# A change to a kernel

A Trainium2 kernel in Tile. Each change is traced through the code before it is run; then its result is given, and at the end why.

## The inputs

From the reference program:

~~~python
D_MODEL = 1024
BATCH = 1
SEQ = 512
DEPTH = 2
HEAD_DIM = 128
N_MEM_TOK = 256
MEM_HEADS = 4
MEM_W = MEM_HEADS * HEAD_DIM
A_GROUPS = ((128, 1), (512, 4), (2048, 16))
N_A_GROUPS = len(A_GROUPS)
A_HEADS = 8
A_W = A_HEADS * HEAD_DIM
B_Q_HEADS = 8
B_KV_HEADS = 2
B_GROUP = B_Q_HEADS // B_KV_HEADS
B_W = B_Q_HEADS * HEAD_DIM
B_KV_W = B_KV_HEADS * HEAD_DIM
MIX_W = A_W
BRANCH_W = MIX_W + MEM_W
IN_A = 3 * N_A_GROUPS * A_W + MEM_W + BRANCH_W
IN_B = B_W + 2 * B_KV_W + MEM_W + BRANCH_W
ROPE_THETA = 500000.0
ROT_DIM_A = HEAD_DIM // 4
AXIAL_THETA = 10000.0
GRID_W = 64
Q_BLOCK = 128
EPS = 1e-6
N_A = (DEPTH + 1) // 2
N_B = DEPTH // 2
kernel_name = 'hybrid_dilated_axial_gqa_encoder'
_drawn_inputs = setup_inputs
def setup_inputs(seed: int = 0) -> dict:
    key = jax.random.key(seed)
    ks = jax.random.split(key, 16)
    nrm = jax.random.normal
    f32 = jnp.float32
    return {
        'x': nrm(ks[0], (BATCH, SEQ, D_MODEL), f32),
        'mem': nrm(ks[1], (BATCH, N_MEM_TOK, D_MODEL), f32),
        'norm_g': 1.0 + 0.01 * nrm(ks[2], (DEPTH, D_MODEL), f32),
        'mem_norm_g': 1.0 + 0.01 * nrm(ks[3], (DEPTH, D_MODEL), f32),
        'w_mem_kv': nrm(ks[4], (DEPTH, D_MODEL, 2 * MEM_W), f32) * D_MODEL ** -0.5,
        'mem_qn_g': 1.0 + 0.01 * nrm(ks[5], (DEPTH, HEAD_DIM), f32),
        'mem_kn_g': 1.0 + 0.01 * nrm(ks[6], (DEPTH, HEAD_DIM), f32),
        'w_out': nrm(ks[7], (DEPTH, BRANCH_W, D_MODEL), f32) * BRANCH_W ** -0.5,
        'w_in_a': nrm(ks[8], (N_A, D_MODEL, IN_A), f32) * D_MODEL ** -0.5,
        'qn_a': 1.0 + 0.01 * nrm(ks[9], (N_A, N_A_GROUPS, HEAD_DIM), f32),
        'kn_a': 1.0 + 0.01 * nrm(ks[10], (N_A, N_A_GROUPS, HEAD_DIM), f32),
        'w_in_b': nrm(ks[11], (N_B, D_MODEL, IN_B), f32) * D_MODEL ** -0.5,
        'qn_b': 1.0 + 0.01 * nrm(ks[12], (N_B, HEAD_DIM), f32),
        'kn_b': 1.0 + 0.01 * nrm(ks[13], (N_B, HEAD_DIM), f32),
    }
def setup_inputs(seed=0):
    import zlib
    import numpy as np
    out = dict(_drawn_inputs(seed))
    spreads = {}
    factors = {'norm_g': 8.0,
     'mem_norm_g': 8.0,
     'mem_qn_g': 8.0,
     'mem_kn_g': 8.0,
     'qn_a': 8.0,
     'kn_a': 8.0,
     'qn_b': 8.0,
     'kn_b': 8.0}
    for name, (base, spread) in spreads.items():
        noise = np.random.default_rng([zlib.crc32(name.encode()), seed]).standard_normal(out[name].shape)
        drawn = base * np.exp(spread * noise) if base else spread * noise
        out[name] = __import__('jax').numpy.asarray(drawn.astype(out[name].dtype))
    for name, factor in factors.items():
        out[name] = (out[name] * factor).astype(out[name].dtype)
    return out
~~~

## The kernel

This version passes the check below. Parts that the changes do not touch are left out, as marked.

~~~python
import math
from contextlib import ExitStack
import numpy as np
import concourse.bass as bass
import concourse.tile as tile
from concourse import mybir
from concourse._compat import with_exitstack
F32 = mybir.dt.float32
F32R = mybir.dt.float32r
AF = mybir.ActivationFunctionType
ALU = mybir.AluOpType
AX = mybir.AxisListType
PSUM = bass.MemoryType.PSUM
DRAM = bass.MemoryType.DRAM
D, S, NM = 1024, 512, 256
EPS = 1e-6
QS = 128 ** -0.5
TCKW = {}
NBIG, NM4, NS2, SCRATCH = 7, 23, 14, 2048
RING, LEAD = 4, 2
BULK, ACTIVE, SET_AT, MEM_B, PREP_Y, PREP_B, HALF, SET_B = 2, 2, 15, 14, 1, 1, {"a": 3, "b": 3, "o": 0}, 12
MEM_STEP = 1, 1
MEM_D = 4
PAUSE = 2
# ... lines 25 to 30 stand in the diff
A_ORDER = "01234567mab"
PLAN = ["W2"] + ["T2"] * 2 + ["W1", "W2s"] + ["W2" if c.isdigit() else "W1" for c in A_ORDER[1:]] + ["W2"] + ["O1"] * 2 + ["T2b"] * 2 + ["W1bs", "W2c"] + ["W1b"] * 4 + ["W2b", "W1o"]
SEQ = [1, 2, 0] + list(range(3, len(PLAN)))
T4_AT = {4: 4}
T1_DMA = 17
SUM_AT = {"T1": 7, "T3": 10}
KEEP_C = {0: 14, 3: 14, 4: 12}
KEEP = {"T2": 8, "T2b": 6, "O1": 6, "W1": 9, "W2": 10, "W2s": 9, "W1bs": 9, "W2c": 9, "W1b": 7, "W2b": 9, "W1o": 7}
class Driver:
    def __init__(self):
        self.slot = 0
        self.urgent = []
        self.bulk = []
        self.after = []
# ... lines 45 to 48 left out
    def free(self):
        due = [t for t in self.banks if t[0] <= self.slot + 1]
        self.banks = [t for t in self.banks if t[0] > self.slot + 1]
        for _, gen in due:
# ... lines 53 to 86 left out
        self.after = []
# ... lines 88 to 94 left out
        self.after = []
    def drain(self):
        while self.urgent or self.bulk or self.first or self.banks:
# ... lines 98 to 100 left out
def trunk_kernel(ctx: ExitStack, tc: tile.TileContext, x, mem, wall, norm_g, mem_norm_g, gcol,
                 qn_a, kn_a, qn_b, kn_b, ident_d, mask_d, tab_a, tab_b, out):
    nc = tc.nc
    V, A, G, T = nc.vector, nc.scalar, nc.gpsimd, nc.tensor
# ... lines 105 to 112 left out
    def m4(dt=F32, name="m4"):
        return pool.tile([128, 1024], dt, tag="m4", name=name, bufs=NM4)
    def s2(dt=F32, name="s2"):
        return pool.tile([128, 512], dt, tag="s2", name=name, bufs=NS2)
    def pj(name="pj"):
        return psum.tile([128, 512], F32, tag="pj", name=name, bufs=4)
    def at(name="at"):
        return psum.tile([128, 512], F32, tag="at", name=name, bufs=4)
    def sm(n, name):
        return small.tile([128, n], F32, tag="sm%d" % n, name=name)
    def split(hi, lo, src, act=True):
        if act:
            A.copy(hi, src)
        else:
            V.tensor_copy(hi, src)
        V.tensor_tensor(lo, src, hi.bitcast(F32), ALU.subtract)
    def mm3(o, lh, ll, rh, rl, start, stop):
        T.matmul(o, lh, rh, start=start, stop=False, skip_group_check=True)
        T.matmul(o, lh, rl, start=False, stop=False, skip_group_check=True)
        T.matmul(o, ll, rh, start=False, stop=stop, skip_group_check=True)
    def mm_early(o, a, b, c, d, start):
        T.matmul(o, a, b, start=start, stop=False, skip_group_check=True)
        T.matmul(o, c, d, start=False, stop=False, skip_group_check=True)
    def mm_late(o, a, b, stop):
        T.matmul(o, a, b, start=False, stop=stop, skip_group_check=True)
# ... lines 138 to 142 left out
    class Weights:
        def __init__(self):
            self.items, self.last, self.need, self.allocs, self.sums = [], [], [], [], []
            self.users, self.kinds = {}, []
            g = 0
            for c in SEQ:
                kind, d = PLAN[c], sum(pieces(k) for k in PLAN[:c])
                base = len(self.items)
                if kind in GROUPS:
                    units, nb = GROUPS[kind]
                    if kind == "O1":
                        n = PLAN[c - 1] == "O1"
                        for x in range(2):
                            self.items.append((c, "P", x))
                            self.last.append(g + 5)
                            self.allocs.append(((c, "P", x), d + x, kind))
# ... lines 159 to 162 left out
                    for u in range(units):
                        for x in (2 * u, 2 * u + 1):
                            self.items.append((c, "P", x))
                            self.last.append(g + (u + 1) * nb - 1)
                            self.allocs.append(((c, "P", x), d, kind))
# ... lines 168 to 171 left out
                else:
                    n = 1 if kind in ("W1", "W1b", "W1bs", "W1o") else 2
                    at = {k: [d + i * n + x for x in range(n)] for i, k in enumerate(("11", "21", "12", "22") if kind == "W1o" else ("21", "11", "12", "22"))}
                    if kind == "W2c":
                        at = {k: [(d + 4 * (k[1] == "1") + o, w, x) for x in range(n)] for k, o, w in (("21", 0, 3), ("11", 1, 1), ("12", 1, 1), ("22", 0, 3))}
                    self.allocs += [((c, k, x), at[q][x], kind) for k, q in LOADS for x in range(n)]
                    for k in ORDER[:5] + ("T4", "T3") if kind == "W1o" else ORDER:
                        for x in range(n):
                            self.items.append((c, k, x))
                            self.last.append(g)
                            self.need.append(len(self.items))
                            if k[0] == "T":
                                self.sums.append(((c, k, x), at["11" if k == "T1" else "22"][x]))
# ... lines 185 to 188 left out
            assert sum(pieces(k) for k in PLAN) == wall.shape[0]
            self.g = -1
            self.live = 0
            self.tile, self.load_at, self.at, self.lo_at = {}, {}, {}, {}
            self.n_hi = self.n_lo = self.taken = 0
            self.op, self.hi_at = [], []
        def use(self, key):
            if key[1] == "T4":
                key = (key[0], "21", key[2])
            self.users[key] -= 1
            if not self.users[key]:
                self.live -= 1
        def load(self, queue, t, d, **how):
            if isinstance(d, tuple):
                d, w, x = d
# ... lines 204 to 211 stand in the diff
                self.tile[key] = m4(name="wl")
# ... lines 213 to 219 stand in the diff
            for n, (key, d) in enumerate(self.sums[:8]):
                if want and key != want:
                    continue
                c, k, x = key
                if not c and not force and self.g < SUM_AT.get(k, 0):
                    break
                if k == "T1" and c >= T1_DMA:
                    if not self.ripe(self.load_at, key, force):
                        continue
                    self.load(G, self.tile[key], d, accum_op=ALU.add)
                elif k == "T1":
                    if not (self.ripe(self.load_at, key, force, 4 if c in KEEP_C else None) and self.ripe(self.at, (c, "11", x), force)):
                        continue
                    V.tensor_tensor(self.tile[key], self.tile[key], self.tile[c, "11", x], ALU.add)
                    self.use((c, "11", x))
                elif k == "T2":
                    if not (self.ripe(self.load_at, key, force) and self.ripe(self.at, (c, "T1", x), force, 1 if c < T1_DMA else None)):
                        continue
                    G.dma_start(self.tile[key], self.tile[c, "T1", x], accum_op=ALU.add)
                    self.use((c, "T1", x))
                elif k == "T3":
                    if not self.ripe(self.load_at, key, force):
                        continue
                    self.load(G, self.tile[key], d, accum_op=ALU.add)
                else:
                    if not (self.ripe(self.lo_at, (c, "21", x), force, 1) and self.ripe(self.at, (c, "T2", x), force, T4_AT.get(c))):
                        continue
                    self.tile[key] = self.tile[c, "21", x]
                    G.dma_start(self.tile[key], self.tile[c, "T2", x], accum_op=ALU.add)
                    self.use((c, "T2", x))
                self.at[key] = self.g
# ... lines 251 to 256 stand in the diff
                return False
            if i >= RING and self.last[i - RING] > self.g - (not force and self.items[i - RING][1] != "P"):
                return False
# ... lines 260 to 266 stand in the diff
        def lo(self):
            i = self.n_lo
# ... lines 269 to 275 stand in the diff
            while self.n_lo < n:
                if self.n_hi == self.n_lo:
                    key = self.items[self.n_hi]
                    if key not in self.at:
                        self.dma()
                    while key not in self.at:
                        assert self.sum(True, key) or self.sum(True), (self.g, key)
                    assert self.hi(True), (self.g, key)
                self.lo()
        def advance(self):
            self.g += 1
            for _ in range(1 if self.kinds[self.g] == "W1bs" else 2):
                if self.n_lo < self.n_hi and self.hi_at[self.n_lo] < self.g:
                    self.lo()
            self.sum()
            if self.hi():
                self.hi()
            self.dma()
# ... lines 294 to 299 left out
    W = Weights()
    def chunk(units, nb, group, evac):
        ps = [None] * nb
        for u in range(units):
            w = []
            for h, l in (W.take(), W.take()):
                w += [(h[:, k * 512:(k + 1) * 512], l[:, k * 512:(k + 1) * 512]) for k in range(2)]
            for b in range(nb):
# ... lines 308 to 313 left out
                W.advance()
# ... lines 315 to 317 left out
    def s_chunk(n, act, ev, tokens=True, pre=None, half=False, soon=False, tight=False, place=None, pairs=False, K=4, tail=None):
        units, per = n // 256, 1024 // n
        bank, snap = [None, None, None], {}
        def keep(name, u, b):
            t = snap[name, u] = place({"z": "11", "s5": "22", "s2": "12", "s3": "21"}[name], u) if place else s2(name="sn")
            A.copy(t, b)
# ... lines 324 to 330 left out
        def diff(u):
            if (u, "22") not in snap:
                c = snap[u, "22"] = snap["s5", u]
                V.tensor_tensor(c, c, snap["s3", u], ALU.subtract)
        def add(q, name, u, b):
# ... lines 336 to 341 left out
            V.tensor_tensor(t, b, t, ALU.subtract if q == "12" else ALU.add)
# ... lines 343 to 345 left out
        after = ((keep, "z"), (add, "11", "z"), (keep, "s5"), (keep, "s2"), (add, "12", "s2"), (keep, "s3"), (add, "21", "s3"))
        def mid(u, b):
            t = snap["21", u] = s2(name="sn")
# ... lines 349 to 352 left out
        for i, (a, s, fresh) in enumerate(PRODUCTS[:5] + (("22", 2, True), ("S3", 1, False)) if tail else PRODUCTS):
            while a not in act:
                drv.tick()
            if fresh:
                bank[s] = [(at if s == 2 else pj)() for _ in range(units)]
            for x in range(K // per):
                wh, wo = [t.rearrange("p (c k e) -> p k c e", c=2, e=256) if pairs else t.rearrange("p (k c) -> p k c", c=n) for t in W.take()]
                ah, al = act[a][:, 0], act[a][:, 1]
                def regions():
                    for b in range(2):
                        o = bank[s][b] if units == 2 else bank[s][0][:, b * 256:(b + 1) * 256]
                        for k in range(per):
                            yield b, k, x * per + k, slice(b * 128, (b + 1) * 128), o
                if tail and i == 6:
                    for b, c in ((0, slice(0, 512)), (1, slice(0, 512))):
                        o, ts = bank[s][b][:, c], slice(b * 128, (b + 1) * 128)
                        for k in range(per):
                            mm_early(o, ah[:, k, ts], wh[:, k, c], al[:, k, ts], wh[:, k, c], False)
                        for k in range(per):
                            mm_late(o, ah[:, k, ts], wo[:, k, c], k == per - 1)
                        while ("21", 1) not in snap:
# ... lines 374 to 376 left out
                    continue
                for b, k, kk, bs, o in regions():
# ... lines 379 to 382 left out
                    st = fresh and kk == 0 and (units == 2 or b == 0)
                    if tokens:
                        mm_early(o, ah[:, kk, bs], wh[:, k], al[:, kk, bs], wh[:, k], st)
                    else:
                        mm_early(o, wh[:, k, bs], ah[:, kk], wh[:, k, bs], al[:, kk], st)
                for b, k, kk, bs, o in regions():
                    if tokens:
                        mm_late(o, ah[:, kk, bs], wo[:, k], kk == K - 1)
                    else:
                        mm_late(o, wo[:, k, bs], ah[:, kk], kk == K - 1)
                drv.free()
                W.advance()
# ... lines 395 to 397 left out
                        d = 2 if f is keep or tight and i == 1 else 2 + u + (units == 1 and i == 6 and not soon)
                        drv.release(f(*arg, u, bank[s][u]), d)
                drv.tick()
    def rstd_of(ss, n):
        r = sm(n, "rstd")
        e = sm(n, "mse")
        G.tensor_scalar(e, ss, EPS, None, ALU.add)
        G.tensor_tensor(r, e, half[:, 0:n], ALU.pow)
        return r
    ident = pool.tile([128, 128], F32, name="ident")
    gc = pool.tile([128, 10], F32, name="gc")
    gk = pool.tile([128, 3], F32, name="gk")
    tabs = pool.tile([128, 2048], F32, tag="tabs", name="tabs", bufs=1)
    mask = tabs[:, 0:512]
# ... lines 412 to 420 stand in the diff
            per = 1024 // n
            self.tiles = [[m4(F32R, "act").rearrange("p (k t) -> p k t", k=per) for _ in range(8 // per)] for _ in range(2)]
            self.part = [[t[:, k] for t in ts for k in range(per)] for ts in self.tiles]
            self.per = per
        def block(self, part, j, cs):
            return self.tiles[part][4 * j // self.per][:, 4 * j % self.per:4 * j % self.per + 4, cs]
    def norm_1(xb, both=False):
        ss = sm(2, "ss")
        for j in range(2):
            jk = s2(name="sq")
            if both and j:
                V.tensor_tensor_reduce(jk, xb[j], xb[j], 1.0 / 1024.0, 0.0, ALU.mult, ALU.add, ss[:, j:j + 1])
            else:
                A.activation(jk, xb[j], AF.Square, scale=1.0 / 32.0, accum_out=ss[:, j:j + 1])
# ... lines 435 to 437 left out
    def norm_2(xb, r, row, js=(0, 1)):
        for j in js:
            V.scalar_tensor_tensor(xb[j], xb[j], r, row[j], ALU.mult, ALU.mult)
    def turn4(src, hi, lo, mid=None):
        p = at("xT")
        for k in range(4):
            T.transpose(p[:, k * 128:(k + 1) * 128], src[:, k * 128:(k + 1) * 128], ident)
        p = p.rearrange("p (k t) -> p k t", k=4)
        if mid:
            mid()
        if hi is not None:
            split(hi, lo, p)
        return p
    def norm_3(xb, dst, c0, j):
        cs = slice(c0, c0 + 128)
        turn4(xb[j], dst.block(0, j, cs), dst.block(1, j, cs))
    def nat(b):
        return lambda act, p, k: act.part[p][k][:, b * 128:(b + 1) * 128]
    NAT = [nat(b) for b in range(4)]
    def proj_t(act, sels, evac, mid=None):
        def group(w, u, b, p):
            for k in range(4):
                kk = 4 * u + k
                mm_early(p, sels[b](act, 0, kk), w[k][0], sels[b](act, 1, kk), w[k][0], kk == 0)
            if mid:
                mid(u, b)
            for k in range(4):
                kk = 4 * u + k
                mm_late(p, sels[b](act, 0, kk), w[k][1], kk == 7)
        chunk(2, len(sels), group, evac)
    part = {}
    full = {}
    def whole(k, c):
        full[k, c] = s2(name="f" + k).rearrange("p (k t) -> p k t", k=4)
        return full[k, c]
    def slot(H, k, c):
        if c == 0:
            part[k] = big(F32R, "h" + k).rearrange("p (a k t) -> p a k t", a=2, k=4)
        else:
            H[k] = part[k]
        cs = slice(c * 128, (c + 1) * 128)
        return part[k][:, 0, :, cs], part[k][:, 1, :, cs]
    def first_t(H, top, c):
        ps = [(k, turn4(top[j], *slot(H, k, c))) for k, j in (("12", 1), ("11", 0))]
        for k, p in ps:
            A.copy(whole(k, c), p)
    def diffs_t(H, low, c):
        f22 = whole("22", c)
        A.copy(f22, turn4(low[1], None, None))
        p = turn4(low[0], None, None)
        yield 1
        s1, s3 = whole("S1", c), whole("S3", c)
        V.tensor_tensor(s1, p, f22, ALU.subtract)
        V.tensor_tensor(s3, full["11", c], p, ALU.subtract)
        split(*slot(H, "S1", c), s1)
    def rest_t(H, c, ds, spread=False):
        def put(k, f):
            hi, lo = slot(H, k, c)
            A.copy(hi, f)
            (drv.soon if spread and c and k == "S2" else drv.late)(lambda: V.tensor_tensor(lo, f, hi.bitcast(F32), ALU.subtract))
        s1, s2_, s4, s3, f22 = [full.pop((k, c)) for k in ("S1", "11", "12", "S3", "22")]
        V.tensor_tensor(s2_, s1, s2_, ALU.subtract)
        if not spread:
            V.tensor_tensor(s4, s4, s2_, ALU.add)
        put("S2", s2_)
        if spread:
# ... lines 504 to 514 left out
    def head_sq(p, n=4, by=QS):
        ss = sm(n, "hss")
        for j in range(n):
            jk = small.tile([128, 128], F32, tag="junk", name="junk", bufs=2)
            A.activation(jk, p[:, j * 128:(j + 1) * 128], AF.Square, scale=by, accum_out=ss[:, j:j + 1])
        return rstd_of(ss, n)
    def head_mul(p, r, n=4, dst=None):
        xn = (s2(name="xn") if dst is None else dst).rearrange("p (a b) -> p a b", b=128)
        V.tensor_tensor(xn[:, 0:n], p.rearrange("p (a b) -> p a b", b=128)[:, 0:n],
                        r[:, 0:n, None].to_broadcast([128, n, 128]), ALU.mult)
        return xn
    def transpose4(xn, n=4):
        p = at("qT")
        for j in range(n):
            T.transpose(p[:, j * 128:(j + 1) * 128], xn[:, j, :], ident)
# ... lines 530 to 534 left out
    def row_load(name, src):
        t = m4(name="row")
# ... lines 537 to 539 left out
    def mem_norm(layer):
        row_load("m", mem_norm_g[layer:layer + 1, :])
        t = [m4(name="m") for _ in range(2)]
        for b in range(2):
            nc.sync.dma_start(t[b], mem[b * 128:(b + 1) * 128])
# ... lines 545 to 549 left out
        M = Act(NM)
        for b in range(2):
            for j in range(2):
                norm_3(t[b], M, b * 128, j)
            yield 1
        Ms[layer] = M
    def put_norm(q, gain, hi, lo, wait=0):
        drv.late(lambda: A.activation(hi, q, AF.Copy, scale=gain))
        if wait:
            yield wait
        drv.soon(lambda: V.scalar_tensor_tensor(lo, q, gain, hi.bitcast(F32), ALU.mult, ALU.subtract))
        yield 1
    def mem_kv(layer, M, mid=None):
        kt_ = [m4(F32R, "kmT").rearrange("p (h t) -> p h t", h=4) for _ in range(2)]
        vt_ = [m4(F32R, "vm").rearrange("p (b e) -> p b e", b=2) for _ in range(2)]
        raw = None if layer else m4(name="vr")
        def ev_k(b, p):
            r = head_sq(p) if layer else head_sq(p, by=rm[:, 2 + b:3 + b])
            def rest():
                if not layer:
                    G.tensor_scalar(r, r, rm[:, b:b + 1], None, ALU.mult)
# ... lines 571 to 573 left out
                cs = slice(b * 128, (b + 1) * 128)
                yield from put_norm(q, gk_m[layer], kt_[0][:, :, cs], kt_[1][:, :, cs], LO_K[layer])
            drv.release(rest(), 2)
            yield 1
        def ev_v(b, p):
            t = s2(name="vr") if layer else raw[:, b * 512:b * 512 + 512]
            A.activation(t, p, AF.Copy, scale=0.5 if layer else rm[:, 4 + b:5 + b])
            yield HI_V[layer]
            A.copy(vt_[0][:, b], t)
            yield LO_V[layer]
            V.tensor_tensor(vt_[1][:, b], t, vt_[0][:, b].bitcast(F32), ALU.subtract)
            yield 1
        proj_t(M, NAT[:2], ev_k, mid)
        proj_t(M, NAT[:2], ev_v)
        return kt_, vt_
    def pipeline(n, *stages, ready=None, step=1):
        last = max(k for k, _, _ in stages)
        for t in range(n + last):
            while ready and t < n and not ready(t):
# ... lines 593 to 600 left out
    def mem_attn(qm, km, vm, put, step):
        sc, pr, pts, tp, oo = {}, {}, {}, {}, {}
        def score(i):
            h, b2 = divmod(i, 2)
            sp = sc[i] = at("sm").rearrange("p (b k) -> p b k", b=2)
            for j in range(2):
                cs = slice((2 * b2 + j) * 128, (2 * b2 + j + 1) * 128)
                mm3(sp[:, j, :], qm[h // 2][0][:, h % 2, cs], qm[h // 2][1][:, h % 2, cs], km[0][:, h, :], km[1][:, h, :], True, True)
        def top(i):
            pr[i] = (sm(2, "nmm"), sm(2, "denm"), sm(2, "rdm"), s2(name="pm").rearrange("p (b k) -> p b k", b=2))
            V.tensor_reduce(pr[i][0], sc[i], axis=AX.X, op=ALU.max, negate=True)
        def exps(i):
            nm, den, rd, pp = pr[i]
            sp = sc.pop(i)
            for j in range(2):
                A.activation(pp[:, j], sp[:, j], AF.Exp, bias=nm[:, j:j + 1], accum_out=den[:, j:j + 1])
        def recip(i):
            V.reciprocal(pr[i][2], pr[i][1])
        def scale(i):
            _, _, rd, pp = pr[i]
            for j in range(2):
                A.activation(pp[:, j], pp[:, j], AF.Copy, scale=rd[:, j:j + 1])
        def turn(i):
            pp = pr.pop(i)[3]
            pt2 = m4(F32R, "pmT").rearrange("p (a k q) -> p a k q", a=2, k=2)
# ... lines 626 to 630 left out
        def hi(i):
            A.copy(pts[i][0], tp[i])
        def lo(i):
# ... lines 634 to 652 left out
    def out_rest(ys, acc, done, evac):
# ... lines 654 to 660 left out
        for bs in ((0, 1), (2, 3)):
            for n in range(2):
                if len(ws) == n:
                    ws.append([])
                    for h, l in (W.take(), W.take()):
                        ws[n] += [(h[:, k * 512:(k + 1) * 512], l[:, k * 512:(k + 1) * 512]) for k in range(2)]
                w = ws[n]
                for b in bs:
                    cs = slice(b * 128, (b + 1) * 128)
                    while any(y is None for y in ys):
                        drv.tick()
                    p = pj()
                    for k in range(4):
                        mm_early(p, ys[k][0][:, cs], w[k][0], ys[k][0][:, cs], w[k][1], k == 0)
                    for k in range(4):
                        mm_late(p, ys[k][1][:, cs], w[k][0], k == 3)
                    drv.free()
                    drv.release(ev(n, b, p), 2)
                    W.advance()
                    drv.tick()
    def gates(od, o_done, o_here, direct, forms=False):
        ys, yf, y_done, YW = [None] * 4, [None, None], set(), {}
        def gate(H, first, g, half=False):
            yt = None if forms else [[m4(F32R, "y").rearrange("p (h t) -> p h t", h=2) for _ in range(2)] for _ in range(2)] if g == 2 else None
            if g < 2:
                yf[g] = [m4(name="yf") for _ in range(2)]
            def ev(q, u, t):
                i, j = int(q[0]) - 1, int(q[1]) - 1
                h0, ts = first + 2 * j, slice(i * 256, (i + 1) * 256)
                hs, got = (h0, h0 + 1), {}
                tv = t.rearrange("p (h t) -> p h t", h=2)
                def load():
                    if "o" not in got and all(h in o_done for h in hs):
                        o = got["o"] = s2(name="og")
                        nc.sync.dma_start(o.rearrange("p (h t) -> p h t", h=2), od[h0:h0 + 2, :, ts].rearrange("h p t -> p h t"))
                        got[h0] = got[h0 + 1] = o.rearrange("p (h t) -> p h t", h=2)
                    for n, h in enumerate(hs):
                        if h in got:
                            continue
                        if h in o_here:
                            got[h] = o_here[h][:, None, ts].to_broadcast([128, 2, 256])
                        elif h in o_done and (hs[1 - n] in direct):
                            o = s2(name="og")[:, 0:256]
                            nc.sync.dma_start(o, od[h, :, ts])
                            got[h] = o[:, None, :].to_broadcast([128, 2, 256])
                def times(dst):
                    if "o" in got:
                        V.tensor_tensor(dst, t, got["o"], ALU.mult)
                    else:
                        dv = dst.rearrange("p (h t) -> p h t", h=2)
                        for n, h in enumerate(hs):
                            V.tensor_tensor(dv[:, n], tv[:, n], got[h][:, n], ALU.mult)
                load()
                th = s2(name="th")
                A.activation(th, t, AF.Tanh, scale=0.5)
                yield 1
                V.scalar_tensor_tensor(t, th, 1.0, t, ALU.add, ALU.mult)
                yield 1
                if not all(h in got for h in hs):
                    load()
                    while not all(h in got for h in hs):
                        yield 1
                        load()
                    if not all(h in o_here for h in hs):
                        yield 1
                if g < 2:
                    times(yf[g][j][:, i * 512:(i + 1) * 512])
                    y_done.add((g, i, j))
                    return
                times(t)
# ... lines 731 to 734 left out
                A.copy(yt[j][0][:, :, ts], tv)
                yield 1
                V.tensor_tensor(yt[j][1][:, :, ts], tv, yt[j][0][:, :, ts].bitcast(F32), ALU.subtract)
# ... lines 738 to 742 left out
        def prep_y():
            def wait(*gi):
                while not {(g, i, j) for g, i in gi for j in range(2)} <= y_done:
                    yield 1
            def put(k, src):
                t = big(F32R, "y" + k)
                for j in range(2):
                    js = slice(j * 512, (j + 1) * 512)
                    lo = t[:, 1024 + j * 512:1024 + (j + 1) * 512]
                    A.copy(t[:, js], src[j])
                    V.tensor_tensor(lo, src[j], t[:, js].bitcast(F32), ALU.subtract)
                YW[k] = t.rearrange("p (a k t) -> p a k t", a=2, k=4)
            while None in yf:
# ... lines 756 to 764 left out
            s1 = [s2(name="ys") for _ in range(2)]
            for j in range(2):
                V.tensor_tensor(s1[j], a21[j], a22[j], ALU.subtract)
# ... lines 768 to 770 left out
            for j in range(2):
                V.tensor_tensor(s1[j], s1[j], a11[j], ALU.subtract)
# ... lines 773 to 780 left out
            for j in range(2):
                V.tensor_tensor(a21[j], a11[j], a21[j], ALU.subtract)
# ... lines 783 to 787 left out
        def prep_l():
            def put(k, src):
                t = m4(F32R, "yl" + k)
                drv.late(lambda: A.copy(t[:, 0:512], src))
                drv.soon(lambda: V.tensor_tensor(t[:, 512:1024], src, t[:, 0:512].bitcast(F32), ALU.subtract))
                YL[k] = t.rearrange("p (a k t) -> p a k t", a=2, k=2)
            while ys[2] is None:
# ... lines 795 to 797 left out
            while ys[0] is None:
# ... lines 799 to 801 left out
            while ys[1] is None or ys[3] is None:
                yield 1
            a11, a21, a12, a22 = ys
            s1, s2_ = s2(name="yl"), s2(name="yl")
            V.tensor_tensor(s1, a21, a22, ALU.subtract)
            put("S1", s1)
            yield 1
            V.tensor_tensor(s2_, s1, a11, ALU.subtract)
# ... lines 810 to 816 left out
            V.tensor_tensor(a21, a11, a21, ALU.subtract)
            put("S3", a21)
        return gate, prep_y, YW, (prep_l, YL) if forms else ys
    def out_proj(YW, ys, src, evac, tiles, half=False, last=None):
# ... lines 821 to 839 left out
        def ev_l(q, u, t):
            b, n = 2 * (int(q[0]) - 1) + u, int(q[1]) - 1
            while (n, b) not in done:
# ... lines 843 to 845 left out
        def sum_11(u, z, p):
            t = s2(name="sn")
            A.copy(t, p)
# ... lines 849 to 855 left out
            if name == "z":
                G.dma_start(acc[b][n], t, accum_op=ALU.add)
            else:
                V.tensor_tensor(t, t, acc[b][n], ALU.add)
        def sum_21(u, t, p):
            assert (0, 2 + u) in done
            V.tensor_tensor(t, p, acc[2 + u][0], ALU.add)
        def final(u, t, t22, p, c):
            V.tensor_tensor(t[:, c], p, t[:, c], ALU.add)
            last(0, 2 + u, t, c)
            V.tensor_tensor(t22[:, c], t22[:, c], p, ALU.subtract)
            last(1, 2 + u, t22, c)
        s_chunk(512, YL, ev_l, tight=True, K=2, tail=(sum_kept, sum_21, final, sum_11))
    xv = x.rearrange("(p c) d -> c p d", c=4)
# ... lines 870 to 891 stand in the diff
    def prep():
        n = {}
        for c in range(5):
            if c < 4:
                n[c] = norm_1(xb[c], c == 2)
            if c:
                norm_2(xb[c - 1], n[c - 1], rows["x"])
            if 1 < c < 4:
                first_t(H, xb[c - 2], c - 2)
            yield 1
        def forms(c):
            yield from diffs_t(H, xb[2 + c], c)
            yield 3
            yield from rest_t(H, c, (2, 2, 2))
        drv.spawn(forms(1), 1)
        yield from forms(0)
    def setup():
        nc.sync.dma_start(mask, mask_d)
        nc.sync.dma_start(tabA, tab_a.rearrange("p (b c d) -> p b c d", b=2, c=4))
        nc.sync.dma_start(grA[:, 0:3], qn_a[0:1, :, 0:32].to_broadcast([128, 3, 32]))
        nc.sync.dma_start(grA[:, 3:6], kn_a[0:1, :, 0:32].to_broadcast([128, 3, 32]))
        yield 4
        V.tensor_tensor(gk, gc[:, 0:3], gc[:, 3:6], ALU.mult)
        V.tensor_scalar(gk, gk, QS, None, ALU.mult)
        V.tensor_scalar(gc[:, 6:8], gc[:, 6:8], QS, None, ALU.mult)
        V.memset(gk[0:32, :], 1.0)
        V.tensor_scalar(grA[:, 0:3], grA[:, 0:3], QS, None, ALU.mult)
        yield 6
        for cs_ in range(2):
# ... lines 921 to 938 stand in the diff
        e = sm(1, "mse")
        G.tensor_tensor(e, ss[b][:, 0:1], ss[b][:, 1:2], ALU.add)
# ... lines 941 to 965 stand in the diff
            W.hi(True)
# ... lines 967 to 973 stand in the diff
    v0w = v0d.rearrange("(p c) d -> c p d", c=4)
    def ev_v0(q, u, t):
        i, j = int(q[0]) - 1, int(q[1]) - 1
        nc.sync.dma_start(v0w[2 * i + u][:, j * 512:(j + 1) * 512], t)
        yield 1
    km, vm = mem_kv(0, M, ahead)
    s_chunk(512, H, ev_v0, tight=True)
    od = dram.tile([12, 128, S], F32, name="od", bufs=1)
    o_done, o_here = set(), {}
    def put_od(i, t=None):
        if t is None:
            return s2(name="o")
        if i in DIRECT:
            o_here[i] = t
# ... lines 988 to 990 left out
    qm = [[m4(F32R, "qm").rearrange("p (h t) -> p h t", h=2) for _ in range(2)] for _ in range(2)]
    seen = [0]
    def ev_qm(q, u, t):
# ... lines 994 to 998 left out
        p = at("qT")
        for n in range(4):
            T.transpose(p[:, n * 128:(n + 1) * 128], t[:, (n % 2 * 2 + n // 2) * 128:(n % 2 * 2 + n // 2 + 1) * 128], ident)
        p = p.rearrange("p (h t) -> p h t", h=2)
        hi, lo = [v[:, :, i * 256:(i + 1) * 256] for v in qm[j]]
        yield from put_norm(p, gq_m[0], hi, lo)
        seen[0] += 1
    s_chunk(256, H, ev_qm)
    def mem_a():
        while seen[0] < 4:
            yield 1
        yield from mem_attn(qm, km, vm, lambda h, t=None: put_od(8 + h, t), MEM_STEP[0])
    drv.later(mem_a())
    def head_chunk(h):
        qk0 = m4(name="qk0").rearrange("p (a t) -> p a t", a=2)
        qs = m4(name="qs").rearrange("p (a t) -> p a t", a=2)
        ks = m4(name="ks").rearrange("p (a t) -> p a t", a=2)
        v12 = m4(name="v12").rearrange("p (b a e) -> p b a e", b=4, a=2)
        n_done = [0]
        def ev(q, u, t):
# ... lines 1019 to 1022 left out
            if j:
                A.copy(v12[:, b], t[:, 256:512].rearrange("p (a e) -> p a e", a=2))
# ... lines 1025 to 1028 left out
            G.tensor_tensor(ta[:, 0:n], xn[:, 0:n, 0:32], ropeA[:, 0, b, s0:s0 + n], ALU.mult)
            G.tensor_tensor(tb_[:, 0:n], xn[:, 0:n, 0:32], ropeA[:, 1, b, s0:s0 + n], ALU.mult)
            yield Y[1]
            V.tensor_tensor(xn[:, 0:n, 0:16], ta[:, 0:n, 0:16], tb_[:, 0:n, 16:32], ALU.subtract)
# ... lines 1033 to 1035 left out
            cs = slice(b * 128, (b + 1) * 128)
            def put():
                if j:
                    A.activation(ks[:, 0, cs], p[:, 0], AF.Copy, scale=gk[:, 1:2])
                    V.tensor_scalar(ks[:, 1, cs], p[:, 1], gk[:, 2:3], None, ALU.mult)
                else:
                    A.copy(qs[:, :, cs], p[:, 1:3])
                    A.copy(qk0[:, 0].rearrange("p (a c) -> p c a", c=4)[:, b], p[:, 0])
                    V.tensor_scalar(qk0[:, 1].rearrange("p (a c) -> p c a", c=4)[:, b], p[:, 3], gk[:, 0:1], None, ALU.mult)
# ... lines 1045 to 1049 left out
    def attn_a(h, qk0, qs, ks, v12, n_done):
        while n_done[0] < 8:
            yield 1
        st = small.tile([128, 2, 2, 4], F32, tag="st", name="st", bufs=2)
        prob = [m4(name="p").rearrange("p (b k) -> p b k", b=4) for _ in range(2)]
        todo = []
        def exps():
            for o, b, c0, c1 in todo:
                A.activation(prob[o][:, b, c0:c1], prob[o][:, b, c0:c1], AF.Exp, bias=st[:, o, 0, b:b + 1],
                             scale=-1.0, accum_out=st[:, o, 1, b:b + 1])
# ... lines 1060 to 1062 left out
        for o in range(2):
            new = []
            for b2 in range(2):
                sp = at("sa").rearrange("p (b k) -> p b k", b=2)
                mine = []
                for i in range(2):
                    b = 2 * b2 + i
                    cs = slice(b * 128, (b + 1) * 128)
                    if o == 0:
                        lo, hi = max(0, 128 * b - 64), min(S, 128 * b + 192)
                        c0 = lo - (128 * b - 64)
                        c1 = c0 + hi - lo
                        T.matmul(sp[:, i, c0:c1], qk0[:, 0, cs], qk0[:, 1, lo:hi], start=True, stop=True, skip_group_check=True)
                    else:
                        c0, c1 = 0, 256
                        for gg in range(2):
                            T.matmul(sp[:, i, gg * 128:(gg + 1) * 128], qs[:, gg, cs], ks[:, gg, cs],
                                     start=True, stop=True, skip_group_check=True)
# ... lines 1081 to 1093 left out
        def load_v0():
            v0 = s2(name="v0").rearrange("p (b e) -> p b e", b=4)
            hs = slice(h * 128, (h + 1) * 128)
# ... lines 1097 to 1118 left out
        V.tensor_tensor(d[:, 0], nm, own[:, :, 0], ALU.subtract)
        V.tensor_tensor(d[:, 1], nm, oth_[:, :, 0], ALU.subtract)
        e = small.tile([128, 2, 8], F32, tag="e", name="e", bufs=2)
        drv.soon(lambda: A.activation(e, d, AF.Exp))
# ... lines 1123 to 1125 left out
        V.tensor_tensor(w[:, 0], e[:, 0], own[:, :, 1], ALU.mult)
        V.tensor_tensor(w[:, 1], e[:, 1], oth_[:, :, 1], ALU.mult)
# ... lines 1128 to 1132 left out
        V.tensor_tensor(c.rearrange("p o b -> p (o b)"), e[:, 0], rd, ALU.mult)
        if h == 7:
            V.tensor_scalar(c, c, 0.5, None, ALU.mult)
# ... lines 1136 to 1138 left out
        def scale(o):
            for b in range(4):
                c0, c1 = (64 if o == 0 and b == 0 else 0), (192 if o == 0 and b == 3 else 256)
                pb = prob[o][:, b, c0:c1]
                if h == 7:
                    A.activation(pb, pb, AF.Copy, scale=c[:, o, b:b + 1])
                else:
                    V.tensor_scalar(pb, pb, c[:, o, b:b + 1], 0.5, ALU.mult, ALU.mult)
        def turn(o):
            if o:
                parts = [[(b, k) for b in range(4)] for k in range(2)]
                pts[o] = m4(name="pT").rearrange("p (k t) -> p k t", k=2)
            else:
                parts = [[(0, 0), (3, 1), (0, 1), (1, 0)], [(1, 1), (2, 0), (2, 1), (3, 0)]]
                pts[o] = [m4(F32R, "pT") for _ in range(2)]
            for i, part in enumerate(parts):
                pt = at("pt")
                for n, (b, k) in enumerate(part):
                    T.transpose(pt[:, n * 128:(n + 1) * 128], prob[o][:, b, k * 128:(k + 1) * 128], ident)
                def copy(pt=pt, i=i):
                    if o:
                        (V.tensor_copy if i else A.copy)(pts[o][:, i], pt)
                    else:
                        js = slice(i * 512, (i + 1) * 512)
                        split(pts[0][0][:, js], pts[0][1][:, js], pt)
                drv.late(copy)
        def split_v0():
            v = [s2(F32R, "v0").rearrange("p (b e) -> p b e", b=4) for _ in range(2)]
            split(v[0], v[1], v0)
            return v
        def pv(o):
            oo = at("oo")
            if o:
                for b in range(4):
                    cs = slice(b * 128, (b + 1) * 128)
                    for k in range(2):
                        T.matmul(oo[:, cs], v12[:, b, k], pts[o][:, k, cs], start=(k == 0), stop=(k == 1), skip_group_check=True)
            else:
                vh, vl = v0s
                for m in range(4):
                    ms = slice(m * 256, (m + 1) * 256)
# ... lines 1180 to 1227 left out
    ropeB = pool.tile([128, 2048], F32, tag="tabs", name="tabs", bufs=1).rearrange("p (a c b e) -> p a c b e", a=2, c=2, b=4)
# ... lines 1229 to 1263 left out
    def ev_qmb(q, u, t):
# ... lines 1265 to 1270 left out
        hi, lo = [v[:, :, i * 256:(i + 1) * 256] for v in qm_b[j]]
# ... lines 1272 to 1277 left out
        yield from mem_attn(qm_b, km, vm, lambda h, t=None: put_ob(8 + h, t), MEM_STEP[1])
# ... lines 1279 to 1305 left out
    def ev_qkv(q, u, t):
        i, j = int(q[0]) - 1, int(q[1]) - 1
        b = 2 * i + u
        cs = slice(b * 128, (b + 1) * 128)
        if j:
            hi, lo = [v[:, b] for v in vb]
# ... lines 1312 to 1315 left out
        else:
            cs = slice(u * 128, (u + 1) * 128)
            yield from ev_rot(t, 0, (b, 1), *[v[i][:, :, cs] for v in qs_b[0]], YB[0])
            q_done.update((0, b, j) for j in range(2))
    def attn_b():
        sc, pr, pts, tp, rs, oo = {}, {}, {}, {}, {}, {}
        def score(i):
            h, b = divmod(i, 4)
            qh, ql = qs_b[h // 4]
            cs = slice(b % 2 * 128, (b % 2 + 1) * 128)
# ... lines 1326 to 1335 left out
        def scale(i):
            _, _, rd, pp = pr[i]
# ... lines 1338 to 1346 left out
        def hi(i):
            b2, j = divmod(i, 2)
            A.copy(pts[b2][0][:, :, j * 128:(j + 1) * 128], tp[i])
        def lo(i):
# ... lines 1351 to 1405 left out
def _weights(w_in_a, w_in_b, w_mem_kv, w_out):
    wa, wb = w_in_a[0], w_in_b[0]
    out = []
    def cols(w, *starts, n=512):
# ... lines 1410 to 1453 left out
def _arrays(inputs):
    f = {k: np.asarray(v) for k, v in inputs.items()}
    ident, mask, tab_a, tab_b = _constants()
# ... lines 1457 to 1479 left out
~~~

## The check

Each version is built for the chip and then run in the instruction-level simulator with its race detector on. The run must end, and the outputs must be finite and agree with the reference within bounds. A version can fail by a data race, a semaphore race, a deadlock, NaN or inf, wrong values, a read of memory that it has not written, or a refusal by the build. The simulator fills memory that was never written with NaN and refuses most reads of bytes that still belong to an earlier tile. Tile gives a tile its slot at its first write; tiles of one tag take their slots in the order in which the code first writes them, while other ready work may be reordered; a deadlock over slots is found when the kernel is built. The race detector takes semaphore waits and drains, with what follows from them, as order. Queue order serves between TensorE's matmuls and transposes, except in the row-tile case below; on another engine it does not order a compute instruction's write after an earlier compute instruction's read, whatever the distance. It also counts as data races, when nothing orders them, two engines on one PSUM bank and 32-partition quadrant, reads included; two matmuls from different row tiles of one tiling mode into one bank and quadrant; and two Pool instructions in which different Q7 cores both read or both write the same 16 partitions, the cores being counted from each operand's start partition. A wait on an engine's compute instruction covers its earlier compute instructions. Most reads of SBUF or PSUM bytes last written under another tensor's name are refused, padding included.

## Change 1, to the kernel above

~~~diff
--- before.py
+++ after.py
@@ -25,6 +25,7 @@
 DIRECT, DIRECT_B = (7,), (3, 4, 5, 6, 7)
 LO_K, TURN_K, HI_V, LO_V = (4, 4), (8, 6), (1, 6), (9, 2)
 PD = 2
+FINE, WARM, START_KEEP = 2, 12, 10
 EO = 2, 2, 1, 2, 2, 1
 YB = {"m": (2, 2), "k": (1, 1, 1), 0: (1, 2, 1), 1: (1, 2, 1)}
 Y = [3, 2, 2, 2, 3, 2, 2, 1, 1, 1]
@@ -204,8 +205,8 @@
                 queue.dma_start(t.rearrange("p (c e) -> p c e", c=2), wall[d:d + w + 1:w].rearrange("c p e -> p c e")[:, :, 512 * x:512 * x + 512], **how)
             else:
                 queue.dma_start(t, wall[d], **how)
-        def dma(self, most=9):
-            while self.allocs and self.live < KEEP_C.get(self.allocs[0][0][0], KEEP[self.allocs[0][2]]) and most:
+        def dma(self, most=9, then=None):
+            while self.allocs and self.live < (START_KEEP if self.g < 3 else 99) and self.live < KEEP_C.get(self.allocs[0][0][0], KEEP[self.allocs[0][2]]) and most:
                 most -= 1
                 key, d, _ = self.allocs.pop(0)
                 self.live += 1
@@ -213,7 +214,14 @@
                 self.load_at[key] = self.g
                 if key[1][0] != "T":
                     self.at[key] = self.g
-                self.load(nc.sync, self.tile[key], d)
+                if len(self.load_at) > FINE:
+                    self.load(nc.sync, self.tile[key], d)
+                    continue
+                for c in (slice(0, 512), slice(512, 1024)):
+                    nc.sync.dma_start(self.tile[key][:, c], wall[d][:, c])
+                    if then:
+                        then()
+                        then = None
         def ripe(self, at, key, force, n=None):
             return key in at and (force or self.g - at[key] >= (LEAD if n is None else n))
         def sum(self, force=False, want=None):
@@ -251,6 +259,8 @@
                 self.sums.pop(n)
                 return True
             return False
+        def cuts(self, i):
+            return (slice(0, 512), slice(512, 1024)) if i < FINE else (slice(0, 1024),)
         def hi(self, force=False):
             i = self.n_hi
             if i >= len(self.items) or not self.ripe(self.at, self.items[i], force, 1 if self.items[i][1] == "T1" and self.items[i][0] < T1_DMA else None):
@@ -260,7 +270,8 @@
             self.n_hi += 1
             wh = pool.tile([128, 1024], F32R, tag="wh", name="wh", bufs=RING)
             wo = pool.tile([128, 1024], F32R, tag="wo", name="wo", bufs=RING)
-            A.copy(wh, self.tile[self.items[i]])
+            for c in self.cuts(i):
+                A.copy(wh[:, c], self.tile[self.items[i]][:, c])
             self.hi_at.append(self.g)
             self.op.append((wh, wo))
             return True
@@ -269,7 +280,8 @@
             self.n_lo += 1
             wh, wo = self.op[i]
             key = self.items[i]
-            V.tensor_tensor(wo, self.tile[key], wh.bitcast(F32), ALU.subtract)
+            for c in self.cuts(i):
+                V.tensor_tensor(wo[:, c], self.tile[key][:, c], wh[:, c].bitcast(F32), ALU.subtract)
             self.lo_at[key] = self.g
             self.use(key)
         def ready(self, n):
@@ -412,9 +424,9 @@
     ropeA = tabs[:, 512:2048].rearrange("p (c b s e) -> p c b s e", c=2, b=4, s=6)
     half = pool.tile([128, 8], F32, name="half")
     rm = pool.tile([128, 6], F32, name="rm")
-    ones = tabs[0:1, 0:128]
+    zero = tabs[:, 0:128]
+    V.memset(zero, 0.0)
     V.memset(half, -0.5)
-    V.memset(ones, 1.0)
     A.activation(small.tile([128, 1], F32, tag="sm1", name="warm"), half[:, 0:1], AF.Exp)
     class Act:
         def __init__(self, n):
@@ -870,22 +882,22 @@
     xt = [m4(name="x") for _ in range(4)]
     rows = {}
     mt = [m4(name="m") for _ in range(2)]
-    nc.scalar.dma_start(ident, ident_d)
-    row0 = m4(name="row0")[0:1, :]
-    nc.sync.dma_start(row0, mem_norm_g[0:1, :])
-    nc.sync.dma_start(mt[0][:, 0:512], mem[0:128, 0:512])
-    W.dma(2)
-    nc.sync.dma_start(mt[1], mem[128:256])
-    nc.sync.dma_start(mt[0][:, 512:1024], mem[0:128, 512:1024])
+    def mem_load(b, j):
+        nc.sync.dma_start(mt[b][:, j * 512:(j + 1) * 512], mem[b * 128:(b + 1) * 128, j * 512:(j + 1) * 512])
+    W.dma(2, lambda: mem_load(0, 0))
+    mem_load(1, 0)
+    W.dma(1)
+    mem_load(0, 1)
+    W.dma(1)
+    mem_load(1, 1)
     W.dma(2)
     row_load("x", norm_g[0:1, :])
-    W.dma(2)
     tabA = s2(name="tabA")[:, 0:256].rearrange("p (b c d) -> p b c d", b=2, c=4)
     grA = s2(name="grA")[:, 0:192].rearrange("p (s c) -> p s c", s=6)
     nc.sync.dma_start(gc, gcol)
     for c in range(4):
         nc.sync.dma_start(xt[c], xv[c])
-        if c % 2 and c < 3:
+        if c == 1:
             W.dma(2)
     H, H2 = {}, {}
     xb = [halves(t) for t in xt]
@@ -921,18 +933,18 @@
             V.tensor_tensor(ropeA[:, cs_], tabA[:, cs_, :, None, :].to_broadcast([128, 4, 6, 32]),
                             grA[:, None].to_broadcast([128, 4, 6, 32]), ALU.mult)
             yield 1
-    row = [at("row") for _ in range(2)]
-    def spread(j, *cols):
-        for c in cols:
-            cs = slice(256 * c, 256 * c + 256)
-            T.matmul(row[j][:, cs], ones, row0[:, 512 * j + 256 * c:512 * j + 256 * c + 256], start=True, stop=True, skip_group_check=True)
-    spread(0, 0, 1)
+    gm = s2(name="gm")[0:16, 0:128]
+    gmc = pool.tile([128, 16], F32, name="gmc")
+    nc.scalar.dma_start(gm, mem_norm_g.rearrange("l (k p) -> (l k) p", p=128))
+    nc.scalar.dma_start(ident, ident_d)
+    idle = at("idle")
+    for _ in range(WARM):
+        T.matmul(idle[:, 0:128], zero, zero, start=True, stop=True, skip_group_check=True)
+    gt = at("gt")[:, 0:16]
+    T.transpose(gt, gm, ident[0:16, 0:16])
+    V.tensor_copy(gmc, gt)
     mb, M = [halves(t) for t in mt], Act(NM)
     ss = [sm(2, "ss") for _ in range(2)]
-    mg = {}
-    def times(b, j):
-        t = mg[b, j] = s2(name="mg")
-        V.tensor_tensor(t, mb[b][j], row[j], ALU.mult)
     def square(b, j):
         A.activation(s2(name="sq"), mb[b][j], AF.Square, scale=1.0 / 32.0, accum_out=ss[b][:, j:j + 1])
     def factor(b):
@@ -941,25 +953,21 @@
         r = rstd_of(e, 1)
         for k, by in enumerate((1.0, QS, 0.5)):
             G.tensor_scalar(rm[:, 2 * k + b:2 * k + b + 1], r, by, None, ALU.mult)
-    def place_m(b, j, act=True, p=None):
-        cs = slice(b * 128, (b + 1) * 128)
-        split(M.block(0, j, cs), M.block(1, j, cs), p or turn4(mg[b, j], None, None), act)
-    square(0, 0)
-    times(0, 0)
-    spread(1, 0)
-    p = turn4(mg[0, 0], None, None)
-    spread(1, 1)
+    def place_m(b, j, act=True):
+        p = turn4(mb[b][j], None, None)
+        for k in range(4):
+            kk, cs = 4 * j + k, slice(b * 128, (b + 1) * 128)
+            hi, lo, g = M.part[0][kk][:, cs], M.part[1][kk][:, cs], gmc[:, kk:kk + 1]
+            if act:
+                A.activation(hi, p[:, k], AF.Copy, scale=g)
+            else:
+                V.tensor_scalar(hi, p[:, k], g, None, ALU.mult)
+            V.scalar_tensor_tensor(lo, p[:, k], g, hi.bitcast(F32), ALU.mult, ALU.subtract)
     W.hi(True)
-    place_m(0, 0, False, p)
     W.hi(True)
+    place_m(0, 0, False)
     W.lo()
-    times(1, 0)
     W.lo()
-    for b, j in ((1, 0), (0, 1), (1, 1)):
-        square(b, j)
-    for b in range(2):
-        times(b, 1)
-        factor(b)
     def ahead(u, b):
         if (u, b) == (0, 0):
             place_m(1, 0)
@@ -967,7 +975,14 @@
             W.hi(True)
         if (u, b) == (0, 1):
             place_m(0, 1)
+            square(0, 0)
+            square(0, 1)
+            factor(0)
+        if (u, b) == (1, 0):
             place_m(1, 1)
+            square(1, 0)
+            square(1, 1)
+            factor(1)
     drv.spawn(prep(), PD)
     drv.spawn(setup(), SET_AT)
     v0d = dram.tile([S, D], F32, name="v0d", bufs=1)
~~~

### Trace

1. The diff in order.
 - Constants: `FINE, WARM, START_KEEP = 2, 12, 10`.
 - `dma`: a cap of 10 live weight tiles while `self.g < 3`, and the first two tiles (tag m4) loaded as two column halves with a hook `then`.
 - `cuts`, `hi`, `lo`: items 0 and 1 copied and subtracted in two halves of `wh`/`wo`.
 - `ones` becomes `zero = tabs[:, 0:128]`, set to 0.0.
 - Start loads: `row0` is gone, `mt` is loaded in four halves between weights, and `ident` moves later.
 - `row`/`spread` (two at banks) give way to `gm` (s2), `gmc` (pool, [128,16]), `idle` and `gt` (at banks).
 - `place_m` applies the gain after the transpose; `mg` and `times` are gone.
 - `ahead` takes over `square` and `factor`.

2. `dma`, first trips. `SEQ` starts with chunk 1, kind T2, so the first keys are `(1,"P",x)`. In `W.dma(2, ...)` the first key makes `len(self.load_at)` 1; `1 > 2` is false, so columns 0:512 load, `mem_load(0, 0)` runs, and 512:1024 load. The second key gives length 2, again two halves, with `then` now None. The third gives 3 > 2 and one whole load. Could `d` be a tuple, which `wall[d][:, c]` would not take? Tuples come only from `if kind == "W2c"`, so d is an integer here. Both halves of both tiles are written.

3. Does the hook call something undefined? `mt` is allocated before `def mem_load`. Its four calls (0,0), (1,0), (0,1), (1,1) write every row and column of both `mt` tiles.

4. Weight count. Calls of 2, 1, 1, 2 and, at `c == 1`, 2 give 8 loads; `KEEP["T2"]` is 8, so the last sees live 7 and proceeds. Chunks 1 and 2 have four P items each, so all eight are in `self.at`. Can the cap of 10 starve a chunk? Groups g 0 to 7 belong to those two chunks, and from g = 3 the term is 99. No starvation follows.

5. `hi`/`lo` halves. For i = 0, 1 `cuts` yields 0:512 and 512:1024; for i = 2 and later, 0:1024. Items and loads begin with the same keys, and either way the union is the whole tile. `wh[:, c].bitcast(F32)` is a slice then a bitcast, as in `yt[j][0][:, :, ts].bitcast(F32)`. Tile tracks each half's DMA, copy and subtract.

6. `zero`. The memset fills all 128 partitions of 128 columns before the matmuls. Later `nc.sync.dma_start(mask, mask_d)` overwrites them under the same tile `tabs`; Tile orders that write after the matmul reads. Printed lines show no other user of `ones`: `spread(j, *cols)` is removed with it. The left-out lines of `row_load` cannot be inspected.

7. `idle`. Twelve fp32 matmuls, [128,128] by [128,128], write columns 0:128 of one bank with `start=True`. They share the full row tile, so TensorE order serves for the repeated write. Nothing reads `idle`, so no stale bytes matter; its slot is released after the last matmul.

8. `gm`. `mem_norm_g` is [2,1024]; `"l (k p) -> (l k) p"` gives [16,128], row 8l + k. The s2 slice [0:16, 0:128] is filled by one DMA. The transpose has input [16,128], identity [16,16], output [128,16]: shapes agree, fp32 to PSUM. `ident` is loaded before the transpose, and its moved DMA has no earlier executed reader; `prep` is only defined above and spawned later. `V.tensor_copy(gmc, gt)` fills all 16 columns. Column kk for kk 0..7 holds layer 0 feature 128·kk + p.

9. `place_m` indices. For `Act(NM)`, n = 256 and per = 4, so `M.part[0]` has eight entries of [128,256]. For (b,j) = (1,1), k = 3: kk = 7, cs = 128:256. `turn4` returns [128,4,128] with features on partitions, so `p[:, k]` belongs to features 128·(4j+k), matching `gmc[:, kk:kk + 1]`. The gain commutes with the transpose, so hi plus lo is still mem × gain. All of `p` comes from four transposes.

10. Legality and banks. `A.activation(hi, p[:, k], AF.Copy, scale=g)` takes a PSUM input and an SBUF pointer scale; `scalar_tensor_tensor` has one PSUM tensor, one SBUF tensor and a pointer. The Trainium skill's PSUM page allows one PSUM tensor input on VectorE and counts no pointer scalars, and it makes ScalarE and VectorE reading one bank at once a collision. Do the two engines meet over k? They touch one tile `p`, and Tile serializes same-bank pairs of two engines. `gmc` then pointer read on one engine: the skill's VectorE page says the DRAIN after each op does not make that safe; Tile's RAW tracking supplies the wait.

11. Is M ready for each group? Group (0,0) reads kk 0..3 of block 0: `place_m(0, 0, False)` comes before. Group (0,1) needs (1,0), placed at mid (0,0). Group (1,0) needs kk 4..7 of block 0, placed at mid (0,1). Group (1,1) needs (1,1), placed at mid (1,0). Every write precedes its reader in code.

12. `rm`, the moved producer. `ev_k(b)` reads `rm[:, 2 + b:3 + b]`, and a bank of `proj_t` is complete only after u = 1. `factor(0)` runs at mid (0,1), `factor(1)` at mid (1,0), before (1,0) and (1,1) end. Both squares of a block precede its `factor`, so `ss[b]` is filled.

13. m4 slots (23). `mt` now lives until mid (1,0). Before the first advance: 8 weights, 2 `mt`, 1 row, 4 `xt`, 2 tiles of M = 17. At g = 0, items 2 and 3 also pass `lo`, and weights refill to 10: 19, then M's second pair: 21. Two slots remain, and the old row0 is absent. At g = 3 the cap goes to 14, but `mt`'s last readers were issued before that: 14 + 1 + 4 + 4 = 23. The two `kmT` tiles are first written after weights 4 to 7 have passed `lo`, which needs the wh ring, freed by the earlier K projection matmuls; no path leads back to `kmT`. No cycle appears.

14. s2 and at slots. `mg` is gone and `gm` is released after one transpose; `sq` tiles are short. `idle` and `gt` replace two `row` banks and die sooner. The new SBUF tile `gmc` is 64 bytes; the sum cannot be formed because the small pool's lines are left out.

15. Weighing: no fault was found. The riskiest new access is the per-partition gain in `place_m`, read as `gmc[:, kk:kk + 1]`; it is closed by `V.tensor_copy(gmc, gt)` after the transpose of a fully loaded `gm`. Residual risks are the unseen space total and slot order around `kmT`. The forecast is a pass.

Verdict before the run: it passes the check (chance of passing: 86 in 100).

### Result

The version passed the check. It also gave the right result on a Trainium2 chip.

## Why change 1 passed

A near version deadlocked:

~~~text
DeadlockException: Deadlock detected!
Tile act_138 (needed by I-239, InstTensorScalarPtr from kernel.py::965) is waiting for a slot of tag 'm4' of pool 'pool' (bufs=23); all of that tag's slots are held by act_135, act_136, act_137, m_82, m_83, row_102, wl_100, wl_109, wl_111, wl_206, wl_208, wl_210, wl_212, wl_214, wl_216, wl_218, wl_220, wl_222, wl_98, x_78, x_79, x_80, x_81.
If the tiles on a line above must be live at the same time, raise bufs= for their tag or give some of them another tag.
  line 1491, in kernel: with tile.TileContext(nc) as tc:
~~~

From that version to this one:

~~~diff
--- before.py
+++ after.py
@@ -26,5 +26,5 @@
 LO_K, TURN_K, HI_V, LO_V = (4, 4), (8, 6), (1, 6), (9, 2)
 PD = 2
-FINE, WARM = 2, 12
+FINE, WARM, START_KEEP = 2, 12, 10
 EO = 2, 2, 1, 2, 2, 1
 YB = {"m": (2, 2), "k": (1, 1, 1), 0: (1, 2, 1), 1: (1, 2, 1)}
@@ -207,5 +207,5 @@
                 queue.dma_start(t, wall[d], **how)
         def dma(self, most=9, then=None):
-            while self.allocs and self.live < KEEP_C.get(self.allocs[0][0][0], KEEP[self.allocs[0][2]]) and most:
+            while self.allocs and self.live < (START_KEEP if self.g < 3 else 99) and self.live < KEEP_C.get(self.allocs[0][0][0], KEEP[self.allocs[0][2]]) and most:
                 most -= 1
                 key, d, _ = self.allocs.pop(0)
~~~

The place most easily broken is tag `m4` (`bufs=23`) while memory normalisation overlaps the weight prefetch. After the eight loads of the first two T2 chunks, the next allocations belong to chunk 0, where `KEEP_C` allows 14 live weights. At the mid call of group (0,1) the two `m` tiles are still needed, along with one row, four `x` and the four tiles of `Act(NM)`. With 14 weights that is 14 + 2 + 1 + 4 + 4 = 25.

The line that keeps it right is `self.live < (START_KEEP if self.g < 3 else 99)`: with 10 weights the same sum is 21. `mt` is last read by `place_m(1, 1)`, `square(1, 0)` and `square(1, 1)`, called at mid (1,0), before g reaches 3, so the cap lifts once those reads have been written.

The near version lacks only this cap. Its message lists 23 holders: three `act`, two `m`, one `row`, thirteen `wl`, four `x`. The wanted `act_138` is the fourth activation tile, likely first written by the `lo` line of `place_m(0, 1)`. The chunk-0 weights held cannot be used before that projection ends. The rule is the message's: Tile found at build that the wanted tile had no slot in its tag.

The trace in hindsight. Step 13 decided it: 8 + 2 + 1 + 4 + 2 = 17 before the first advance, 19 with weights refilled to 10, 21 with M's second pair, and 14 + 1 + 4 + 4 = 23 after g = 3. It did not work out the uncapped sum of 25, so the cap's purpose stayed implicit; step 4 asked only about starvation. The near message bears out its count of early weights: four of the first eight are gone from the holders.

The result settles the open doubts: the `kmT` slot order in step 13, left to a qualitative argument, and the space total of step 15, which rested on left-out lines. Step 6 also left `row_load` unseen.

To carry over. When a change lengthens the life of tiles sharing a slot tag with a prefetcher, add up the tag's live tiles at the prefetcher's limit for each group until the long-lived tiles' last reads. Check that any temporary cap lifts only after those reads.
